# A change to a kernel

A Trainium2 kernel in Tile for eight cores. Each change is traced through the code before it is run; then its result is given, and at the end why.

## The inputs

From the reference program:

~~~python
D_MODEL = 2048
BATCH = 1
SEQ = 1024
DEPTH = 1
N_META = 16
D_ATTN = D_MODEL // 2
D_LRU = D_MODEL // 2
N_HEADS = 8
HEAD_DIM = D_ATTN // (2 * N_HEADS)
V_DIM = 2 * HEAD_DIM
N_LRU_BLOCKS = 8
LRU_BLOCK = D_LRU // N_LRU_BLOCKS
CONV_WIDTH = 4
LRU_C = 8.0
N_BUCKETS = 32
MAX_DISTANCE = 128
Q_BLOCK = 128
NORM_EPS = 1e-6
SUBLN_EPS = 1e-5
D_IN = 4 * D_ATTN + 2 * D_LRU
NEG_INF = -1e30
kernel_name = "hymba_diffattn_rglru_block"
_first_inputs = setup_float32
_narrow_inputs = setup_float32
~~~

The reference program's inputs, by name, type and shape, before any split over the cores:

~~~text
x: bfloat16 [1, 1024, 2048]
meta_tokens: bfloat16 [16, 2048]
rel_bias: bfloat16 [32, 8]
norm_g: bfloat16 [1, 2048]
w_in: bfloat16 [1, 2048, 6144]
conv_w: bfloat16 [1, 4, 1024]
conv_b: bfloat16 [1, 1024]
w_a: bfloat16 [1, 8, 128, 128]
b_a: bfloat16 [1, 1024]
w_x: bfloat16 [1, 8, 128, 128]
b_x: bfloat16 [1, 1024]
lru_lambda: bfloat16 [1, 1024]
lam_q1: bfloat16 [1, 64]
lam_k1: bfloat16 [1, 64]
lam_q2: bfloat16 [1, 64]
lam_k2: bfloat16 [1, 64]
subln_g: bfloat16 [1, 128]
w_out: bfloat16 [1, 2048, 2048]
final_g: bfloat16 [2048]
~~~

## The kernel

This version passes the check below.

~~~python
import math
import numpy as np
from concourse import mybir
import concourse.bass as bass
from concourse.masks import make_identity
BF = mybir.dt.bfloat16
F32 = mybir.dt.float32
ACT = mybir.ActivationFunctionType
ALU = mybir.AluOpType
AX = mybir.AxisListType
G = [list(range(8))]
W8 = ("core_a", "core_b", "hbm")
D = 2048
KT = 16
NM = 16
NT = 8
def input_shard_spec():
    return {
        "rel_bias": (None, W8),
        "conv_w": (None, None, W8),
        "conv_b": (None, W8),
        "b_a": (None, W8),
        "b_x": (None, W8),
        "lru_lambda": (None, W8),
        "w_a": (None, W8, None, None),
        "w_x": (None, W8, None, None),
        "w_out": (None, None, W8),
        "final_g": (W8,),
    }
def buckets():
    d = np.arange(128)
    big = 16 + (np.log(np.maximum(d, 1).astype(np.float32) / np.float32(16)) / np.float32(math.log(8.0)) * np.float32(16)).astype(np.int32)
    return np.where(d < 16, d, np.minimum(big, 31))
def kernel(tc, ins, outs):
    nc = tc.nc
    out = outs[0]
    x = ins["x"][0]
    from contextlib import ExitStack
    es = ExitStack()
    with es:
        cst = es.enter_context(tc.sbuf_pool(name="cst", bufs=1))
        wk = es.enter_context(tc.sbuf_pool(name="wk", bufs=2))
        ps = es.enter_context(tc.psum_pool(name="ps", bufs=4))
        att_all = [cst.tile([128, 8, 128], BF, name=f"att_all{j}") for j in range(NT)]
        CH = [(0, 2), (2, 5), (5, 8)]
        rec_all = [cst.tile([128, 8, (b - a) * 128], BF, name=f"rec_all{i}") for i, (a, b) in enumerate(CH)]
        z_all = [cst.tile([128, 8, 129], F32, name=f"z_all{j}") for j in range(NT)]
        cc = es.enter_context(tc.collective(replica_groups=G, shared_outs=[t[:] for t in att_all + rec_all + z_all], sems=19))
        sems = list(cc.sems)
        def allgather(dst, src):
            s = sems.pop()
            inc = cc.remote_dma_broadcast_einops(dst[:], src, remote_sem=s, repeat="R p f -> S p R f")
            cc.wait_inc(s, inc, acquire=[dst[:]])
        es.enter_context(tc.manual_schedule(engines={mybir.EngineType.PE, mybir.EngineType.SP, mybir.EngineType.Pool}))
        ident = cst.tile([128, 128], BF, name="ident")
        make_identity(nc, ident[:])
        identf = cst.tile([128, 128], F32, name="identf")
        make_identity(nc, identf[:])
        anti = cst.tile([128, 128], BF, name="anti")
        nc.gpsimd.memset(anti[:], 0.0)
        nc.gpsimd.affine_select(out=anti[:], in_=anti[:], compare_op=ALU.not_equal, fill=1.0, base=-127,
                                pattern=[[1, 128]], channel_multiplier=1)
        ones = cst.tile([128, 128], F32, name="ones")
        nc.vector.memset(ones[:], 1.0)
        mhalf = cst.tile([128, 1], F32, name="mhalf")
        nc.vector.memset(mhalf[:], -0.5)
        xts = {}
        def load_x(j):
            t = wk.tile([128, D], BF, name="xt", bufs=5)
            nc.sync.dma_start(out=t[:], in_=x[j * 128:(j + 1) * 128, :])
            xts[j] = t
        wt = cst.tile([128, KT, 6, 128], BF, name="wt")
        wv = ins["w_in"][0].rearrange("(k p) (s c) -> p k s c", p=128, s=6)
        def load_w(s):
            nc.sync.dma_start(out=wt[:, :, s, :], in_=wv[:, :, s, bass.ds(pid * 128, 128)])
        pr = cst.tile([24, 128], BF, name="pr")
        xm = wk.tile([128, D], BF, name="xt", bufs=5)
        lams = cst.tile([128, 4, 64], BF, name="lams")
        rb_row = cst.tile([1, 32], BF, name="rb_row")
        wa = cst.tile([128, 2, 128], BF, name="wa")
        nc.scalar.dma_start(out=xm[0:NM, :], in_=ins["meta_tokens"][:, :])
        nc.scalar.dma_start(out=pr[0:16, :], in_=ins["norm_g"][0].rearrange("(k p) -> k p", p=128))
        nc.scalar.dma_start(out=rb_row[:], in_=ins["rel_bias"][:, :].rearrange("a b -> b a"))
        load_x(0)
        load_x(1)
        pid = nc.sync.partition_id()
        load_w(1)
        load_w(0)
        load_x(2)
        load_x(3)
        load_x(4)
        load_w(2)
        load_w(3)
        load_w(4)
        load_w(5)
        nc.gpsimd.dma_start(out=pr[16:20, :], in_=ins["conv_w"][0])
        for i, n in enumerate(["conv_b", "b_a", "b_x", "lru_lambda"]):
            nc.gpsimd.dma_start(out=pr[20 + i:21 + i, :], in_=ins[n][:, :])
        nc.gpsimd.dma_start(out=wa[:, 0, :], in_=ins["w_a"][0, 0])
        nc.gpsimd.dma_start(out=wa[:, 1, :], in_=ins["w_x"][0, 0])
        sg_row = cst.tile([1, 128], BF, name="sg_row")
        nc.sync.dma_start(out=sg_row[:], in_=ins["subln_g"][:, :])
        for i, n in enumerate(["lam_q1", "lam_k1", "lam_q2", "lam_k2"]):
            nc.sync.dma_start(out=lams[:, i, :], in_=ins[n][0].partition_broadcast(128))
        rb = cst.tile([1, 32], F32, name="rb")
        nc.gpsimd.tensor_copy(rb[:], rb_row[:])
        nc.gpsimd.tensor_scalar(rb[:], rb[:], rb[:, 31:32], None, ALU.subtract)
        rtab = cst.tile([1, 367], BF, name="rtab")
        nc.gpsimd.memset(rtab[:], 0.0)
        nc.gpsimd.memset(rtab[:, 240:367], -1e30)
        bk = buckets()
        for bi in range(31):
            ds_ = np.nonzero(bk == bi)[0]
            lo, hi = 239 - int(ds_[-1]), 240 - int(ds_[0])
            nc.gpsimd.tensor_copy(rtab[:, lo:hi], rb[:, bi:bi + 1].to_broadcast([1, hi - lo]))
        bwin = cst.tile([128, 240], BF, name="bwin")
        rsrc = rtab[:]
        nc.gpsimd.dma_start(out=bwin[:], in_=bass.AP(rsrc.tensor, rsrc.offset, [[rsrc.ap[0][0], 1], [1, 128], [1, 240]]))
        prg = ps.tile([128, 16], BF, name="bk")
        nc.tensor.transpose(prg[:], pr[0:16, :], ident[0:16, 0:16])
        gcol = cst.tile([128, KT], F32, name="gcol")
        nc.vector.tensor_copy(gcol[:], prg[:])
        def fold_g(s, ns=1, eng=None):
            for k in range(KT):
                w_ = wt[:, k, s:s + ns, :]
                (eng or nc.vector).tensor_scalar(w_, w_, gcol[:, k:k + 1], None, ALU.mult)
        hT = cst.tile([128, KT, 1040], BF, name="hT")
        rs = cst.tile([128, NT + 1, 4], F32, name="rs")
        RB = cst.tile([128, 1040], F32, name="RB")
        junk = cst.tile([128, D // 2], BF, name="junk")
        def transp(src, n, col, early):
            for g in range(2):
                tp = ps.tile([128, 8, 128], BF, name="bk") if not early else ps.tile([128, 16, 128], BF, name="s", bufs=2)
                for i in range(8):
                    k = g * 8 + i
                    nc.tensor.transpose(tp[:, i, 0:n], src[0:n, k * 128:(k + 1) * 128], ident[0:n, 0:n])
                dst = hT[:, g * 8:(g + 1) * 8, col:col + n]
                if g == 0:
                    nc.scalar.copy(dst, tp[:, 0:8, 0:n])
                else:
                    nc.vector.tensor_copy(dst, tp[:, 0:8, 0:n])
        dgs = {}
        def stats(src, n, i):
            ss, r = rs[0:n, i, 0:1], rs[0:n, i, 1:2]
            for q in range(2):
                sc, acc = src[0:n, q * 1024:(q + 1) * 1024], rs[0:n, i, 2 + q:3 + q]
                nc.scalar.activation(junk[0:n, :], sc, ACT.Square, accum_out=acc)
            nc.vector.tensor_tensor(ss, rs[0:n, i, 2:3], rs[0:n, i, 3:4], ALU.add)
            nc.vector.tensor_scalar(ss, ss, 1.0 / D, 1e-6, ALU.mult, ALU.add)
            yield 2
            nc.gpsimd.tensor_tensor(r, ss, mhalf[0:n, :], ALU.pow)
            nc.vector.tensor_scalar(rs[0:n, i, 2:3], r, 0.5, None, ALU.mult)
            dg = wk.tile([128, 128], F32, name="dg", bufs=3)
            nc.vector.tensor_scalar(dg[0:n, 0:n], identf[0:n, 0:n], r, None, ALU.mult)
            dgs[i] = dg
        def rowb(n, i, col):
            dg = dgs[i]
            bp = ps.tile([128, n], F32, name="bk")
            nc.tensor.matmul(bp[:], lhsT=ones[0:n, :], rhs=dg[0:n, 0:n], start=True, stop=True)
            nc.scalar.copy(RB[:, col:col + n], bp[:])
        kT = cst.tile([128, 1040], BF, name="kT")
        qT = cst.tile([128, 1024], BF, name="qT")
        V = cst.tile([128, NT, 128], BF, name="V")
        Vm = cst.tile([NM, 128], BF, name="Vm")
        SG = cst.tile([128, NT, 128], BF, name="SG")
        uT = cst.tile([128, 3 + 1040], BF, name="uT")
        nc.vector.memset(uT[:, 0:3], 0.0)
        def proj_T(s, c0, n, evac, pre=None):
            p = ps.tile([128, n], F32, name="bk")
            for k in range(KT):
                nc.tensor.matmul(p[:], lhsT=wt[:, k, s, :], rhs=hT[:, k, c0:c0 + n], start=k == 0, stop=k == KT - 1)
                if k == 7:
                    yield
            if pre:
                pre()
            evac(p)
        def proj_vg(j):
            p = ps.tile([128, 256], F32, name="bk")
            for k in range(KT):
                nc.tensor.matmul(p[:], lhsT=hT[:, k, NM + j * 128:NM + (j + 1) * 128], rhs=wt[:, k, 2:4, :], start=k == 0, stop=k == KT - 1)
            nc.vector.tensor_scalar(V[:, j, :], p[:, 0:128], rs[:, j, 1:2], None, ALU.mult)
            tg = wk.tile([128, 128], F32, name="tg")
            nc.scalar.activation(tg[:], p[:, 128:256], ACT.Tanh, scale=rs[:, j, 2:3])
            nc.vector.scalar_tensor_tensor(SG[:, j, :], tg[:], 1.0, p[:, 128:256], ALU.add, ALU.mult)
        def proj_vmeta():
            p = ps.tile([NM, 128], F32, name="bk")
            for k in range(KT):
                nc.tensor.matmul(p[:], lhsT=hT[:, k, 0:NM], rhs=wt[:, k, 2, :], start=k == 0, stop=k == KT - 1)
            nc.vector.tensor_scalar(Vm[:], p[:], rs[0:NM, NT, 1:2], None, ALU.mult)
        hprev = [None]
        hs, gls = {}, {}
        def lru_a(ci):
            a0, b0 = CH[ci]
            s0 = 0 if ci == 0 else NM + a0 * 128
            s1 = NM + b0 * 128
            n = s1 - s0
            cv = wk.tile([128, 400], F32, name="cv", bufs=1)[:, 0:n]
            cvb = wk.tile([128, 400], BF, name="cvb")[:, 0:n]
            nc.scalar.activation(cv, uT[:, s0:s0 + n], ACT.Identity, scale=cw[0], bias=cb)
            nc.vector.scalar_tensor_tensor(cv, uT[:, s0 + 1:s0 + 1 + n], cw[1], cv, ALU.mult, ALU.add)
            nc.vector.scalar_tensor_tensor(cv, uT[:, s0 + 2:s0 + 2 + n], cw[2], cv, ALU.mult, ALU.add)
            nc.vector.scalar_tensor_tensor(cvb, uT[:, s0 + 3:s0 + 3 + n], cw[3], cv, ALU.mult, ALU.add)
            yield 2
            pa = ps.tile([128, n], F32, name="bk")
            nc.tensor.matmul(pa[:], lhsT=wa[:, 0, :], rhs=cvb, start=True, stop=True)
            px = ps.tile([128, n], F32, name="bk")
            nc.tensor.matmul(px[:], lhsT=wa[:, 1, :], rhs=cvb, start=True, stop=True)
            ta = wk.tile([128, 400], F32, name="ta", bufs=1)[:, 0:n]
            ti = wk.tile([128, 400], F32, name="ti", bufs=1)[:, 0:n]
            nc.scalar.activation(ta, pa[:], ACT.Tanh, scale=0.5, bias=hba)
            nc.scalar.activation(ti, px[:], ACT.Tanh, scale=0.5, bias=hbx)
            a = wk.tile([128, 400], F32, name="a", bufs=1)[:, 0:n]
            nc.scalar.activation(a, ta, ACT.Exp, scale=m4, bias=m4)
            nc.scalar.activation(ta, ta, ACT.Tanh, scale=p4, bias=p4)
            a2 = wk.tile([128, 400], F32, name="cv", bufs=1)[:, 0:n]
            nc.scalar.activation(a2, a, ACT.Square)
            nc.vector.scalar_tensor_tensor(a2, a2, 1.0, ta, ALU.add, ALU.mult)
            nc.scalar.activation(a2, a2, ACT.Sqrt)
            if ci == 0:
                nc.vector.memset(a2[:, 0:1], 1.0)
            nc.vector.scalar_tensor_tensor(ti, ti, 1.0, cvb, ALU.add, ALU.mult)
            nc.vector.scalar_tensor_tensor(ti, ti, 0.5, a2, ALU.mult, ALU.mult)
            h = wk.tile([128, 400], F32, name="hs", bufs=1)[:, 0:n]
            nc.vector.tensor_tensor_scan(h, a, ti, 0.0 if hprev[0] is None else hprev[0], ALU.mult, ALU.add)
            hl = wk.tile([128, 1], F32, name="hl")
            nc.vector.tensor_copy(hl[:], h[:, n - 1:n])
            hprev[0] = hl[:]
            yield 2
            while ci not in gls:
                yield 1
            gl = gls[ci]
            nr = (b0 - a0) * 128
            off = n - nr
            tg = wk.tile([128, 400], BF, name="tgl", bufs=1)[:, 0:nr]
            nc.scalar.activation(tg, gl, ACT.Tanh, scale=0.5)
            nc.vector.scalar_tensor_tensor(tg, tg, 1.0, gl, ALU.add, ALU.mult)
            rc = wk.tile([128, 384], BF, name="rc")[:, 0:nr]
            nc.vector.scalar_tensor_tensor(rc, h[:, off:off + nr], 0.5, tg, ALU.mult, ALU.mult)
            yield 2
            allgather(rec_all[ci], rc)
        def attention(j):
            L = 128 * (j + 1)
            N = L + NM
            split = N > 1024
            S, X = [], []
            for m in range(2):
                S.append(ps.tile([128, 1024], F32, name="s", bufs=2))
                X.append(ps.tile([128, NM], F32, name="bk") if split else None)
            segs = [([S[0][:, c:min(c + 512, N)], S[1][:, c:min(c + 512, N)]], c, min(512, N - c)) for c in range(0, min(N, 1024), 512)]
            if split:
                segs.append(([X[0][:], X[1][:]], 1024, NM))
            wc = max(0, 128 * j - 96)
            win = [(wc, N - wc, 240 - (N - wc))]
            for dst, c, w in segs:
                for m in range(2):
                    pr_ = slice(64 * m, 64 * m + 64)
                    hit = any(max(c, wc) < min(c + w, wc + ww) for wc, ww, _ in win)
                    nc.tensor.matmul(dst[m], lhsT=qT[pr_, j * 128:(j + 1) * 128], rhs=kT[pr_, c:c + w], start=True, stop=not hit)
            for wc, ww, b0 in win:
                for dst, c, w in segs:
                    lo, hi = max(c, wc), min(c + w, wc + ww)
                    if lo >= hi:
                        continue
                    for m in range(2):
                        nc.tensor.matmul(dst[m][:, lo - c:hi - c], lhsT=anti[:], rhs=bwin[:, b0 + lo - wc:b0 + hi - wc],
                                         start=False, stop=True)
            M = min(N, 1024)
            st = wk.tile([128, 16], F32, name="ast", bufs=4)
            E = []
            for m in range(2):
                nm = st[:, m:m + 1]
                nc.vector.reduce_max(nm, S[m][:, 0:M], axis=AX.X, negate=True)
                if split:
                    nc.vector.reduce_max(st[:, 4 + m:5 + m], X[m][:], axis=AX.X, negate=True)
                    nc.vector.tensor_tensor(nm, nm, st[:, 4 + m:5 + m], ALU.min)
                e = wk.tile([128, 1040], BF, name=f"e{m}")
                nc.scalar.activation(e[:, 0:M], S[m][:, 0:M], ACT.Exp, bias=nm, accum_out=st[:, 2 + m:3 + m])
                if split:
                    nc.scalar.activation(e[:, M:N], X[m][:], ACT.Exp, bias=nm, accum_out=st[:, 6 + m:7 + m])
                    nc.vector.tensor_tensor(st[:, 2 + m:3 + m], st[:, 2 + m:3 + m], st[:, 6 + m:7 + m], ALU.add)
                E.append(e)
            l1, l2 = st[:, 2:3], st[:, 3:4]
            nc.vector.reciprocal(st[:, 8:9], l2)
            nc.vector.scalar_tensor_tensor(st[:, 9:10], l1, nlam[:], st[:, 8:9], ALU.mult, ALU.mult)
            nc.vector.scalar_tensor_tensor(st[:, 10:11], l1, 1e-5, l1, ALU.mult, ALU.mult)
            P = E[0]
            nc.vector.tensor_scalar(E[1][:, 0:N], E[1][:, 0:N], st[:, 9:10], None, ALU.mult)
            nc.vector.tensor_tensor(P[:, 0:N], E[1][:, 0:N], E[0][:, 0:N], ALU.add)
            yield 4 if j < 4 else 5
            PT = wk.tile([128, NT, 128], BF, name="PT")
            PTm = wk.tile([NM, 128], BF, name="PTm")
            b = 0
            while b <= j:
                nb = min(4, j + 1 - b)
                tp = ps.tile([128, 4, 128], BF, name="bk")
                for i in range(nb):
                    nc.tensor.transpose(tp[:, i, :], P[:, NM + (b + i) * 128:NM + (b + i + 1) * 128], ident[:])
                if b == 0:
                    nc.scalar.copy(PT[:, b:b + nb, :], tp[:, 0:nb, :])
                else:
                    nc.vector.tensor_copy(PT[:, b:b + nb, :], tp[:, 0:nb, :])
                b += nb
            tp = ps.tile([NM, 128], BF, name="bk")
            nc.tensor.transpose(tp[:], P[:, 0:NM], ident[:])
            nc.vector.tensor_copy(PTm[:], tp[:])
            yield 2
            O = ps.tile([128, 128], F32, name="bk")
            for b in range(j + 1):
                nc.tensor.matmul(O[:], lhsT=PT[:, b, :], rhs=V[:, b, :], start=b == 0, stop=False)
            nc.tensor.matmul(O[:], lhsT=PTm[:], rhs=Vm[:], start=False, stop=True)
            sq = wk.tile([128, 128], BF, name="sq")
            nc.scalar.activation(sq[:], O[:], ACT.Square, accum_out=st[:, 11:12])
            nc.vector.scalar_tensor_tensor(st[:, 12:13], st[:, 11:12], 1.0 / 128, st[:, 10:11], ALU.mult, ALU.add)
            nc.gpsimd.tensor_tensor(st[:, 14:15], st[:, 12:13], mhalf[:], ALU.pow)
            nc.vector.tensor_tensor(st[:, 13:14], st[:, 14:15], rs[:, j, 1:2], ALU.mult)
            an = wk.tile([128, 128], BF, name="an")
            nc.vector.scalar_tensor_tensor(an[:], O[:], st[:, 13:14], SG[:, j, :], ALU.mult, ALU.mult)
            yield 3
            tp = ps.tile([128, 128], BF, name="bk")
            nc.tensor.transpose(tp[:], an[:], ident[:])
            at = wk.tile([128, 128], BF, name="at")
            nc.vector.tensor_scalar(at[:], tp[:], gsub[:], None, ALU.mult)
            yield 1
            allgather(att_all[j], at[:])
        wo = cst.tile([128, KT, 256], BF, name="wo")
        xs = cst.tile([128, NT, 256], BF, name="xs")
        fg = cst.tile([128, 256], BF, name="fg")
        def load_out():
            nc.sync.dma_start(out=wo[:], in_=ins["w_out"][0].rearrange("(k p) c -> p k c", p=128))
            nc.sync.dma_start(out=xs[:], in_=x.rearrange("(t p) d -> p t d", p=128)[:, :, bass.ds(pid * 256, 256)])
            nc.sync.dma_start(out=fg[:], in_=ins["final_g"][:].partition_broadcast(128))
        ops = {}
        def outproj(j):
            ci = [i for i, (a, b) in enumerate(CH) if a <= j < b][0]
            o = (j - CH[ci][0]) * 128
            p = ps.tile([128, 256], F32, name="bk")
            for r in range(8):
                nc.tensor.matmul(p[:], lhsT=rec_all[ci][:, r, o:o + 128], rhs=wo[:, 8 + r, :], start=r == 0, stop=False)
            for r in range(8):
                nc.tensor.matmul(p[:], lhsT=att_all[j][:, r, :], rhs=wo[:, r, :], start=False, stop=r == 7)
            ops[j] = p
        def outpost(j):
            p = ops[j]
            y = wk.tile([128, 256], F32, name="y")
            nc.vector.tensor_tensor(y[:], p[:], xs[:, j, :], ALU.add)
            z = wk.tile([128, 129], F32, name="z")
            sq = wk.tile([128, 256], BF, name="ysq", bufs=1)
            nc.scalar.activation(sq[:], y[:], ACT.Square, accum_out=z[:, 128:129])
            nc.vector.tensor_tensor(z[:, 0:128].bitcast(BF), y[:], fg[:], ALU.mult)
            allgather(z_all[j], z[:])
        def final(j):
            st = wk.tile([128, 2], F32, name="fst")
            zf = z_all[j][:]
            nc.vector.reduce_sum(st[:, 0:1], zf[:, :, 128], axis=AX.X)
            nc.vector.tensor_scalar(st[:, 0:1], st[:, 0:1], 1.0 / D, 1e-6, ALU.mult, ALU.add)
            nc.gpsimd.tensor_tensor(st[:, 1:2], st[:, 0:1], mhalf[:], ALU.pow)
            zz = z_all[j][:].bitcast(BF)[:, :, 0:256]
            nc.vector.tensor_scalar(zz, zz, st[:, 1:2], None, ALU.mult)
            nc.sync.dma_start(out=out[0, j * 128:(j + 1) * 128, :].rearrange("p (r c) -> p r c", r=8), in_=zz)
        secs = []
        def tick():
            for e in list(secs):
                e[1] -= 1
                if e[1] <= 0:
                    try:
                        e[1] = next(e[0]) or 1
                    except StopIteration:
                        secs.remove(e)
        def begin(gen, key):
            secs.append([gen, next(gen) or 1, key])
        def need(key):
            while any(e[2] == key for e in secs):
                tick()
        def unit(gen):
            for _ in gen:
                tick()
            tick()
        def cols(ci, meta):
            a, b = CH[ci]
            return (0 if ci == 0 and meta else NM + a * 128), NM + b * 128
        def X(j):
            if j not in xts:
                load_x(j)
            transp(xts[j], 128, NM + j * 128, j < 3)
            tick()
        def ST(j):
            begin(stats(xts[j], 128, j), ('s', j))
        def RBS(ci):
            for j in range(*CH[ci]):
                need(('s', j))
            if ci == 0:
                need(('s', NT))
                rowb(NM, NT, 0)
            for j in range(*CH[ci]):
                rowb(128, j, NM + j * 128)
        def U(ci):
            p0, p1 = cols(ci, True)
            unit(proj_T(4, p0, p1 - p0, lambda p: nc.vector.tensor_tensor(uT[:, 3 + p0:3 + p1], p[:], RB[:, p0:p1], ALU.mult)))
            begin(lru_a(ci), ('l', ci))
        def GL(ci):
            c0, c1 = cols(ci, False)
            gl = wk.tile([128, 384], BF, name="gl", bufs=1)[:, 0:c1 - c0]
            gls[ci] = gl
            unit(proj_T(5, c0, c1 - c0, lambda p: nc.vector.tensor_tensor(gl, p[:], RB[:, c0:c1], ALU.mult)))
        def K(ci):
            p0, p1 = cols(ci, True)
            unit(proj_T(1, p0, p1 - p0, lambda p: nc.vector.tensor_tensor(kT[:, p0:p1], p[:], RB[:, p0:p1], ALU.mult), lambda: RBS(ci)))
        def Q(ci):
            c0, c1 = cols(ci, False)
            unit(proj_T(0, c0, c1 - c0, lambda p: nc.vector.scalar_tensor_tensor(
                qT[:, c0 - NM:c1 - NM], p[:], 0.125, RB[:, c0:c1], ALU.mult, ALU.mult)))
        def VG(j):
            proj_vg(j)
            tick()
        def A(j):
            begin(attention(j), ('a', j))
        def opgen(j):
            yield 1
            outpost(j)
            yield 2
            final(j)
        def OP(j):
            need(('a', j))
            need(('l', [i for i, (a, b) in enumerate(CH) if a <= j < b][0]))
            outproj(j)
            begin(opgen(j), ('o', j))
            tick()
        transp(xm, NM, 0, True)
        begin(stats(xm, NM, NT), ('s', NT))
        X(0)
        X(1)
        ST(0)
        fold_g(0, 2)
        ST(1)
        K(0)
        X(2)
        Q(0)
        X(3)
        ST(2)
        X(4)
        ST(3)
        ST(4)
        prp = ps.tile([128, 24], BF, name="bk")
        nc.tensor.transpose(prp[:], pr[:], ident[0:24, 0:24])
        prm = cst.tile([128, 24], F32, name="prm")
        nc.vector.tensor_copy(prm[:], prp[:])
        cw = [prm[:, 16 + i:17 + i] for i in range(4)]
        cb = prm[:, 20:21]
        hb = cst.tile([128, 2], F32, name="hb")
        nc.vector.tensor_scalar(hb[:], prm[:, 21:23], 0.5, None, ALU.mult)
        hba, hbx = hb[:, 0:1], hb[:, 1:2]
        sp = cst.tile([128, 4], F32, name="sp")
        nl = prm[:, 23:24]
        nc.vector.scalar_tensor_tensor(sp[:, 0:1], nl, -1.0, nl, ALU.mult, ALU.max)
        nc.scalar.activation(sp[:, 1:2], sp[:, 0:1], ACT.Exp, scale=-1.0)
        nc.scalar.activation(sp[:, 2:3], sp[:, 1:2], ACT.Ln, bias=1.0)
        nc.vector.tensor_scalar(sp[:, 3:4], nl, -1.0, 0.0, ALU.mult, ALU.max)
        sp4 = cst.tile([128, 2], F32, name="sp4")
        nc.vector.scalar_tensor_tensor(sp4[:, 0:1], sp[:, 2:3], 1.0, sp[:, 3:4], ALU.mult, ALU.add)
        nc.vector.tensor_scalar(sp4[:, 1:2], sp4[:, 0:1], -4.0, None, ALU.mult)
        nc.vector.tensor_scalar(sp4[:, 0:1], sp4[:, 0:1], 4.0, None, ALU.mult)
        p4, m4 = sp4[:, 0:1], sp4[:, 1:2]
        fold_g(2, 2)
        K(1)
        Q(1)
        sgp = ps.tile([128, 1], BF, name="bk")
        nc.tensor.transpose(sgp[:], sg_row[:], ident[0:1, 0:1])
        gsub = cst.tile([128, 1], F32, name="gsub")
        nc.vector.tensor_scalar(gsub[:], sgp[:], 0.4, None, ALU.mult)
        lt = wk.tile([128, 2, 64], F32, name="cv", bufs=1)
        ls = cst.tile([128, 4], F32, name="ls")
        nlam = cst.tile([128, 1], F32, name="nlam")
        for i in range(2):
            nc.vector.tensor_tensor(lt[:, i, :], lams[:, 2 * i, :], lams[:, 2 * i + 1, :], ALU.mult)
        nc.vector.reduce_sum(ls[:, 0:2], lt[:], axis=AX.X)
        nc.scalar.activation(ls[:, 2:4], ls[:, 0:2], ACT.Exp)
        nc.vector.scalar_tensor_tensor(nlam[:], ls[:, 3:4], -0.2, ls[:, 2:3], ALU.add, ALU.subtract)
        proj_vmeta()
        VG(0)
        A(0)
        VG(1)
        load_x(5)
        load_x(6)
        load_x(7)
        load_out()
        VG(2)
        fold_g(4, 2)
        VG(3)
        A(1)
        VG(4)
        X(5)
        ST(5)
        A(2)
        X(6)
        ST(6)
        X(7)
        ST(7)
        K(2)
        Q(2)
        A(3)
        U(0)
        GL(0)
        A(4)
        VG(5)
        U(1)
        A(5)
        VG(6)
        GL(1)
        VG(7)
        A(6)
        U(2)
        GL(2)
        A(7)
        for j in range(8):
            OP(j)
        while secs:
            tick()
~~~

## The check

Each version is built for the chip and then run in the instruction-level simulator with its race detector on. The run must end, and the outputs must be finite and agree with the reference within bounds. A version can fail by a data race, a semaphore race, a deadlock, NaN or inf, wrong values, a read of memory that it has not written, or a refusal by the build. The simulator fills memory that was never written with NaN and refuses most reads of bytes that still belong to an earlier tile. Tile gives a tile its slot at its first write; tiles of one tag take their slots in the order in which the code first writes them, while other ready work may be reordered; a deadlock over slots is found when the kernel is built.

## Change 1, to the kernel above

~~~diff
--- before.py
+++ after.py
@@ -47,11 +47,18 @@
         z_all = [cst.tile([128, 8, 129], F32, name=f"z_all{j}") for j in range(NT)]
         cc = es.enter_context(tc.collective(replica_groups=G, shared_outs=[t[:] for t in att_all + rec_all + z_all], sems=19))
         sems = list(cc.sems)
+        clock = [0.0]
+        def mm(out, lhsT, rhs, start, stop):
+            clock[0] += max(0.07, rhs.shape[-1] * 0.000514)
+            nc.tensor.matmul(out, lhsT=lhsT, rhs=rhs, start=start, stop=stop)
+        def tr(out, in_, idn):
+            clock[0] += 0.08
+            nc.tensor.transpose(out, in_, idn)
         def allgather(dst, src):
             s = sems.pop()
             inc = cc.remote_dma_broadcast_einops(dst[:], src, remote_sem=s, repeat="R p f -> S p R f")
             cc.wait_inc(s, inc, acquire=[dst[:]])
-        es.enter_context(tc.manual_schedule(engines={mybir.EngineType.PE, mybir.EngineType.SP, mybir.EngineType.Pool}))
+        es.enter_context(tc.manual_schedule())
         ident = cst.tile([128, 128], BF, name="ident")
         make_identity(nc, ident[:])
         identf = cst.tile([128, 128], F32, name="identf")
@@ -117,7 +124,7 @@
         rsrc = rtab[:]
         nc.gpsimd.dma_start(out=bwin[:], in_=bass.AP(rsrc.tensor, rsrc.offset, [[rsrc.ap[0][0], 1], [1, 128], [1, 240]]))
         prg = ps.tile([128, 16], BF, name="bk")
-        nc.tensor.transpose(prg[:], pr[0:16, :], ident[0:16, 0:16])
+        tr(prg[:], pr[0:16, :], ident[0:16, 0:16])
         gcol = cst.tile([128, KT], F32, name="gcol")
         nc.vector.tensor_copy(gcol[:], prg[:])
         def fold_g(s, ns=1, eng=None):
@@ -133,7 +140,7 @@
                 tp = ps.tile([128, 8, 128], BF, name="bk") if not early else ps.tile([128, 16, 128], BF, name="s", bufs=2)
                 for i in range(8):
                     k = g * 8 + i
-                    nc.tensor.transpose(tp[:, i, 0:n], src[0:n, k * 128:(k + 1) * 128], ident[0:n, 0:n])
+                    tr(tp[:, i, 0:n], src[0:n, k * 128:(k + 1) * 128], ident[0:n, 0:n])
                 dst = hT[:, g * 8:(g + 1) * 8, col:col + n]
                 if g == 0:
                     nc.scalar.copy(dst, tp[:, 0:8, 0:n])
@@ -145,31 +152,31 @@
             for q in range(2):
                 sc, acc = src[0:n, q * 1024:(q + 1) * 1024], rs[0:n, i, 2 + q:3 + q]
                 nc.scalar.activation(junk[0:n, :], sc, ACT.Square, accum_out=acc)
+            yield 2.5
             nc.vector.tensor_tensor(ss, rs[0:n, i, 2:3], rs[0:n, i, 3:4], ALU.add)
             nc.vector.tensor_scalar(ss, ss, 1.0 / D, 1e-6, ALU.mult, ALU.add)
-            yield 2
+            yield 0.3
             nc.gpsimd.tensor_tensor(r, ss, mhalf[0:n, :], ALU.pow)
-            nc.vector.tensor_scalar(rs[0:n, i, 2:3], r, 0.5, None, ALU.mult)
+            yield 1.0
             dg = wk.tile([128, 128], F32, name="dg", bufs=3)
             nc.vector.tensor_scalar(dg[0:n, 0:n], identf[0:n, 0:n], r, None, ALU.mult)
             dgs[i] = dg
         def rowb(n, i, col):
             dg = dgs[i]
             bp = ps.tile([128, n], F32, name="bk")
-            nc.tensor.matmul(bp[:], lhsT=ones[0:n, :], rhs=dg[0:n, 0:n], start=True, stop=True)
+            mm(bp[:], lhsT=ones[0:n, :], rhs=dg[0:n, 0:n], start=True, stop=True)
             nc.scalar.copy(RB[:, col:col + n], bp[:])
         kT = cst.tile([128, 1040], BF, name="kT")
         qT = cst.tile([128, 1024], BF, name="qT")
-        V = cst.tile([128, NT, 128], BF, name="V")
+        VG2 = cst.tile([128, NT, 2, 128], BF, name="VG2")
         Vm = cst.tile([NM, 128], BF, name="Vm")
-        SG = cst.tile([128, NT, 128], BF, name="SG")
         uT = cst.tile([128, 3 + 1040], BF, name="uT")
         nc.vector.memset(uT[:, 0:3], 0.0)
-        def proj_T(s, c0, n, evac, pre=None):
+        def projT(s, c0, n, evac, pre=None):
             p = ps.tile([128, n], F32, name="bk")
             for k in range(KT):
-                nc.tensor.matmul(p[:], lhsT=wt[:, k, s, :], rhs=hT[:, k, c0:c0 + n], start=k == 0, stop=k == KT - 1)
-                if k == 7:
+                mm(p[:], lhsT=wt[:, k, s, :], rhs=hT[:, k, c0:c0 + n], start=k == 0, stop=k == KT - 1)
+                if k % 4 == 3 and k < KT - 1:
                     yield
             if pre:
                 pre()
@@ -177,66 +184,78 @@
         def proj_vg(j):
             p = ps.tile([128, 256], F32, name="bk")
             for k in range(KT):
-                nc.tensor.matmul(p[:], lhsT=hT[:, k, NM + j * 128:NM + (j + 1) * 128], rhs=wt[:, k, 2:4, :], start=k == 0, stop=k == KT - 1)
-            nc.vector.tensor_scalar(V[:, j, :], p[:, 0:128], rs[:, j, 1:2], None, ALU.mult)
-            tg = wk.tile([128, 128], F32, name="tg")
-            nc.scalar.activation(tg[:], p[:, 128:256], ACT.Tanh, scale=rs[:, j, 2:3])
-            nc.vector.scalar_tensor_tensor(SG[:, j, :], tg[:], 1.0, p[:, 128:256], ALU.add, ALU.mult)
+                mm(p[:], lhsT=hT[:, k, NM + j * 128:NM + (j + 1) * 128], rhs=wt[:, k, 2:4, :], start=k == 0, stop=k == KT - 1)
+                if k % 8 == 7 and k < KT - 1:
+                    yield
+            nc.vector.tensor_scalar(VG2[:, j, :, :], p[:], rs[:, j, 1:2], None, ALU.mult)
+            tg = wk.tile([128, 128], BF, name="tg")
+            nc.scalar.activation(tg[:], VG2[:, j, 1, :], ACT.Tanh, scale=0.5)
+            nc.vector.scalar_tensor_tensor(VG2[:, j, 1, :], tg[:], 1.0, VG2[:, j, 1, :], ALU.add, ALU.mult)
         def proj_vmeta():
             p = ps.tile([NM, 128], F32, name="bk")
             for k in range(KT):
-                nc.tensor.matmul(p[:], lhsT=hT[:, k, 0:NM], rhs=wt[:, k, 2, :], start=k == 0, stop=k == KT - 1)
+                mm(p[:], lhsT=hT[:, k, 0:NM], rhs=wt[:, k, 2, :], start=k == 0, stop=k == KT - 1)
             nc.vector.tensor_scalar(Vm[:], p[:], rs[0:NM, NT, 1:2], None, ALU.mult)
         hprev = [None]
         hs, gls = {}, {}
         def lru_a(ci):
             a0, b0 = CH[ci]
+            yield 0.5
+            while any(e[2] == ('l', ci - 1) for e in secs):
+                yield 0.5
             s0 = 0 if ci == 0 else NM + a0 * 128
             s1 = NM + b0 * 128
             n = s1 - s0
             cv = wk.tile([128, 400], F32, name="cv", bufs=1)[:, 0:n]
             cvb = wk.tile([128, 400], BF, name="cvb")[:, 0:n]
             nc.scalar.activation(cv, uT[:, s0:s0 + n], ACT.Identity, scale=cw[0], bias=cb)
+            yield 0.9
             nc.vector.scalar_tensor_tensor(cv, uT[:, s0 + 1:s0 + 1 + n], cw[1], cv, ALU.mult, ALU.add)
             nc.vector.scalar_tensor_tensor(cv, uT[:, s0 + 2:s0 + 2 + n], cw[2], cv, ALU.mult, ALU.add)
+            yield 1.2
             nc.vector.scalar_tensor_tensor(cvb, uT[:, s0 + 3:s0 + 3 + n], cw[3], cv, ALU.mult, ALU.add)
-            yield 2
+            yield 0.8
             pa = ps.tile([128, n], F32, name="bk")
-            nc.tensor.matmul(pa[:], lhsT=wa[:, 0, :], rhs=cvb, start=True, stop=True)
+            mm(pa[:], lhsT=wa[:, 0, :], rhs=cvb, start=True, stop=True)
             px = ps.tile([128, n], F32, name="bk")
-            nc.tensor.matmul(px[:], lhsT=wa[:, 1, :], rhs=cvb, start=True, stop=True)
+            mm(px[:], lhsT=wa[:, 1, :], rhs=cvb, start=True, stop=True)
+            yield 0.4
             ta = wk.tile([128, 400], F32, name="ta", bufs=1)[:, 0:n]
             ti = wk.tile([128, 400], F32, name="ti", bufs=1)[:, 0:n]
             nc.scalar.activation(ta, pa[:], ACT.Tanh, scale=0.5, bias=hba)
             nc.scalar.activation(ti, px[:], ACT.Tanh, scale=0.5, bias=hbx)
+            yield 1.0
             a = wk.tile([128, 400], F32, name="a", bufs=1)[:, 0:n]
             nc.scalar.activation(a, ta, ACT.Exp, scale=m4, bias=m4)
             nc.scalar.activation(ta, ta, ACT.Tanh, scale=p4, bias=p4)
-            a2 = wk.tile([128, 400], F32, name="cv", bufs=1)[:, 0:n]
-            nc.scalar.activation(a2, a, ACT.Square)
-            nc.vector.scalar_tensor_tensor(a2, a2, 1.0, ta, ALU.add, ALU.mult)
-            nc.scalar.activation(a2, a2, ACT.Sqrt)
-            if ci == 0:
-                nc.vector.memset(a2[:, 0:1], 1.0)
             nc.vector.scalar_tensor_tensor(ti, ti, 1.0, cvb, ALU.add, ALU.mult)
-            nc.vector.scalar_tensor_tensor(ti, ti, 0.5, a2, ALU.mult, ALU.mult)
-            h = wk.tile([128, 400], F32, name="hs", bufs=1)[:, 0:n]
-            nc.vector.tensor_tensor_scan(h, a, ti, 0.0 if hprev[0] is None else hprev[0], ALU.mult, ALU.add)
-            hl = wk.tile([128, 1], F32, name="hl")
-            nc.vector.tensor_copy(hl[:], h[:, n - 1:n])
-            hprev[0] = hl[:]
-            yield 2
+            yield 1.0
             while ci not in gls:
-                yield 1
+                yield 0.5
             gl = gls[ci]
             nr = (b0 - a0) * 128
             off = n - nr
             tg = wk.tile([128, 400], BF, name="tgl", bufs=1)[:, 0:nr]
             nc.scalar.activation(tg, gl, ACT.Tanh, scale=0.5)
+            a2 = wk.tile([128, 400], F32, name="cv", bufs=1)[:, 0:n]
+            nc.vector.tensor_tensor(a2, a, a, ALU.mult)
+            nc.vector.scalar_tensor_tensor(a2, a2, 1.0, ta, ALU.add, ALU.mult)
+            yield 1.2
+            nc.scalar.activation(a2, a2, ACT.Sqrt)
             nc.vector.scalar_tensor_tensor(tg, tg, 1.0, gl, ALU.add, ALU.mult)
+            yield 2.0
+            if ci == 0:
+                nc.vector.memset(a2[:, 0:1], 1.0)
+            nc.vector.scalar_tensor_tensor(ti, ti, 0.5, a2, ALU.mult, ALU.mult)
+            h = wk.tile([128, 400], F32, name="hs", bufs=1)[:, 0:n]
+            nc.vector.tensor_tensor_scan(h, a, ti, 0.0 if hprev[0] is None else hprev[0], ALU.mult, ALU.add)
+            yield 1.0
+            hl = wk.tile([128, 1], F32, name="hl")
+            nc.vector.tensor_copy(hl[:], h[:, n - 1:n])
+            hprev[0] = hl[:]
             rc = wk.tile([128, 384], BF, name="rc")[:, 0:nr]
             nc.vector.scalar_tensor_tensor(rc, h[:, off:off + nr], 0.5, tg, ALU.mult, ALU.mult)
-            yield 2
+            yield 0.9
             allgather(rec_all[ci], rc)
         def attention(j):
             L = 128 * (j + 1)
@@ -255,38 +274,46 @@
                 for m in range(2):
                     pr_ = slice(64 * m, 64 * m + 64)
                     hit = any(max(c, wc) < min(c + w, wc + ww) for wc, ww, _ in win)
-                    nc.tensor.matmul(dst[m], lhsT=qT[pr_, j * 128:(j + 1) * 128], rhs=kT[pr_, c:c + w], start=True, stop=not hit)
+                    mm(dst[m], lhsT=qT[pr_, j * 128:(j + 1) * 128], rhs=kT[pr_, c:c + w], start=True, stop=not hit)
             for wc, ww, b0 in win:
                 for dst, c, w in segs:
                     lo, hi = max(c, wc), min(c + w, wc + ww)
                     if lo >= hi:
                         continue
                     for m in range(2):
-                        nc.tensor.matmul(dst[m][:, lo - c:hi - c], lhsT=anti[:], rhs=bwin[:, b0 + lo - wc:b0 + hi - wc],
+                        mm(dst[m][:, lo - c:hi - c], lhsT=anti[:], rhs=bwin[:, b0 + lo - wc:b0 + hi - wc],
                                          start=False, stop=True)
+            yield 0.3
             M = min(N, 1024)
+            f = N / 1040
             st = wk.tile([128, 16], F32, name="ast", bufs=4)
-            E = []
+            E = [wk.tile([128, 1040], BF, name=f"e{m}") for m in range(2)]
             for m in range(2):
                 nm = st[:, m:m + 1]
                 nc.vector.reduce_max(nm, S[m][:, 0:M], axis=AX.X, negate=True)
                 if split:
                     nc.vector.reduce_max(st[:, 4 + m:5 + m], X[m][:], axis=AX.X, negate=True)
                     nc.vector.tensor_tensor(nm, nm, st[:, 4 + m:5 + m], ALU.min)
-                e = wk.tile([128, 1040], BF, name=f"e{m}")
+                if m == 0:
+                    yield 0.2 + 1.1 * f
+            for m in range(2):
+                nm = st[:, m:m + 1]
+                e = E[m]
                 nc.scalar.activation(e[:, 0:M], S[m][:, 0:M], ACT.Exp, bias=nm, accum_out=st[:, 2 + m:3 + m])
                 if split:
                     nc.scalar.activation(e[:, M:N], X[m][:], ACT.Exp, bias=nm, accum_out=st[:, 6 + m:7 + m])
+            yield 0.9 + 2.2 * f
+            if split:
+                for m in range(2):
                     nc.vector.tensor_tensor(st[:, 2 + m:3 + m], st[:, 2 + m:3 + m], st[:, 6 + m:7 + m], ALU.add)
-                E.append(e)
             l1, l2 = st[:, 2:3], st[:, 3:4]
             nc.vector.reciprocal(st[:, 8:9], l2)
             nc.vector.scalar_tensor_tensor(st[:, 9:10], l1, nlam[:], st[:, 8:9], ALU.mult, ALU.mult)
-            nc.vector.scalar_tensor_tensor(st[:, 10:11], l1, 1e-5, l1, ALU.mult, ALU.mult)
             P = E[0]
             nc.vector.tensor_scalar(E[1][:, 0:N], E[1][:, 0:N], st[:, 9:10], None, ALU.mult)
             nc.vector.tensor_tensor(P[:, 0:N], E[1][:, 0:N], E[0][:, 0:N], ALU.add)
-            yield 4 if j < 4 else 5
+            nc.vector.scalar_tensor_tensor(st[:, 10:11], l1, 1e-5, l1, ALU.mult, ALU.mult)
+            yield 0.9 + 1.0 * f
             PT = wk.tile([128, NT, 128], BF, name="PT")
             PTm = wk.tile([NM, 128], BF, name="PTm")
             b = 0
@@ -294,33 +321,36 @@
                 nb = min(4, j + 1 - b)
                 tp = ps.tile([128, 4, 128], BF, name="bk")
                 for i in range(nb):
-                    nc.tensor.transpose(tp[:, i, :], P[:, NM + (b + i) * 128:NM + (b + i + 1) * 128], ident[:])
+                    tr(tp[:, i, :], P[:, NM + (b + i) * 128:NM + (b + i + 1) * 128], ident[:])
                 if b == 0:
                     nc.scalar.copy(PT[:, b:b + nb, :], tp[:, 0:nb, :])
                 else:
                     nc.vector.tensor_copy(PT[:, b:b + nb, :], tp[:, 0:nb, :])
                 b += nb
             tp = ps.tile([NM, 128], BF, name="bk")
-            nc.tensor.transpose(tp[:], P[:, 0:NM], ident[:])
+            tr(tp[:], P[:, 0:NM], ident[:])
             nc.vector.tensor_copy(PTm[:], tp[:])
-            yield 2
+            yield 1.0
             O = ps.tile([128, 128], F32, name="bk")
             for b in range(j + 1):
-                nc.tensor.matmul(O[:], lhsT=PT[:, b, :], rhs=V[:, b, :], start=b == 0, stop=False)
-            nc.tensor.matmul(O[:], lhsT=PTm[:], rhs=Vm[:], start=False, stop=True)
+                mm(O[:], lhsT=PT[:, b, :], rhs=VG2[:, b, 0, :], start=b == 0, stop=False)
+            mm(O[:], lhsT=PTm[:], rhs=Vm[:], start=False, stop=True)
+            yield 0.3
             sq = wk.tile([128, 128], BF, name="sq")
             nc.scalar.activation(sq[:], O[:], ACT.Square, accum_out=st[:, 11:12])
+            yield 0.6
             nc.vector.scalar_tensor_tensor(st[:, 12:13], st[:, 11:12], 1.0 / 128, st[:, 10:11], ALU.mult, ALU.add)
-            nc.gpsimd.tensor_tensor(st[:, 14:15], st[:, 12:13], mhalf[:], ALU.pow)
-            nc.vector.tensor_tensor(st[:, 13:14], st[:, 14:15], rs[:, j, 1:2], ALU.mult)
+            nc.gpsimd.tensor_tensor(st[:, 13:14], st[:, 12:13], mhalf[:], ALU.pow)
+            yield 1.2
             an = wk.tile([128, 128], BF, name="an")
-            nc.vector.scalar_tensor_tensor(an[:], O[:], st[:, 13:14], SG[:, j, :], ALU.mult, ALU.mult)
-            yield 3
+            nc.vector.scalar_tensor_tensor(an[:], O[:], st[:, 13:14], VG2[:, j, 1, :], ALU.mult, ALU.mult)
+            yield 0.7
             tp = ps.tile([128, 128], BF, name="bk")
-            nc.tensor.transpose(tp[:], an[:], ident[:])
+            tr(tp[:], an[:], ident[:])
+            yield 0.4
             at = wk.tile([128, 128], BF, name="at")
             nc.vector.tensor_scalar(at[:], tp[:], gsub[:], None, ALU.mult)
-            yield 1
+            yield 0.5
             allgather(att_all[j], at[:])
         wo = cst.tile([128, KT, 256], BF, name="wo")
         xs = cst.tile([128, NT, 256], BF, name="xs")
@@ -335,9 +365,9 @@
             o = (j - CH[ci][0]) * 128
             p = ps.tile([128, 256], F32, name="bk")
             for r in range(8):
-                nc.tensor.matmul(p[:], lhsT=rec_all[ci][:, r, o:o + 128], rhs=wo[:, 8 + r, :], start=r == 0, stop=False)
+                mm(p[:], lhsT=rec_all[ci][:, r, o:o + 128], rhs=wo[:, 8 + r, :], start=r == 0, stop=False)
             for r in range(8):
-                nc.tensor.matmul(p[:], lhsT=att_all[j][:, r, :], rhs=wo[:, r, :], start=False, stop=r == 7)
+                mm(p[:], lhsT=att_all[j][:, r, :], rhs=wo[:, r, :], start=False, stop=r == 7)
             ops[j] = p
         def outpost(j):
             p = ops[j]
@@ -347,6 +377,7 @@
             sq = wk.tile([128, 256], BF, name="ysq", bufs=1)
             nc.scalar.activation(sq[:], y[:], ACT.Square, accum_out=z[:, 128:129])
             nc.vector.tensor_tensor(z[:, 0:128].bitcast(BF), y[:], fg[:], ALU.mult)
+            yield 1.2
             allgather(z_all[j], z[:])
         def final(j):
             st = wk.tile([128, 2], F32, name="fst")
@@ -354,23 +385,27 @@
             nc.vector.reduce_sum(st[:, 0:1], zf[:, :, 128], axis=AX.X)
             nc.vector.tensor_scalar(st[:, 0:1], st[:, 0:1], 1.0 / D, 1e-6, ALU.mult, ALU.add)
             nc.gpsimd.tensor_tensor(st[:, 1:2], st[:, 0:1], mhalf[:], ALU.pow)
+            yield 1.0
             zz = z_all[j][:].bitcast(BF)[:, :, 0:256]
             nc.vector.tensor_scalar(zz, zz, st[:, 1:2], None, ALU.mult)
             nc.sync.dma_start(out=out[0, j * 128:(j + 1) * 128, :].rearrange("p (r c) -> p r c", r=8), in_=zz)
         secs = []
         def tick():
             for e in list(secs):
-                e[1] -= 1
-                if e[1] <= 0:
+                while e[1] <= clock[0]:
                     try:
-                        e[1] = next(e[0]) or 1
+                        e[1] = clock[0] + next(e[0])
                     except StopIteration:
                         secs.remove(e)
+                        break
+        def skip():
+            clock[0] = max(clock[0], min(e[1] for e in secs))
+            tick()
         def begin(gen, key):
-            secs.append([gen, next(gen) or 1, key])
+            secs.append([gen, clock[0] + next(gen), key])
         def need(key):
             while any(e[2] == key for e in secs):
-                tick()
+                skip()
         def unit(gen):
             for _ in gen:
                 tick()
@@ -395,30 +430,29 @@
                 rowb(128, j, NM + j * 128)
         def U(ci):
             p0, p1 = cols(ci, True)
-            unit(proj_T(4, p0, p1 - p0, lambda p: nc.vector.tensor_tensor(uT[:, 3 + p0:3 + p1], p[:], RB[:, p0:p1], ALU.mult)))
+            unit(projT(4, p0, p1 - p0, lambda p: nc.vector.tensor_tensor(uT[:, 3 + p0:3 + p1], p[:], RB[:, p0:p1], ALU.mult)))
             begin(lru_a(ci), ('l', ci))
         def GL(ci):
             c0, c1 = cols(ci, False)
             gl = wk.tile([128, 384], BF, name="gl", bufs=1)[:, 0:c1 - c0]
             gls[ci] = gl
-            unit(proj_T(5, c0, c1 - c0, lambda p: nc.vector.tensor_tensor(gl, p[:], RB[:, c0:c1], ALU.mult)))
+            unit(projT(5, c0, c1 - c0, lambda p: nc.vector.tensor_tensor(gl, p[:], RB[:, c0:c1], ALU.mult)))
         def K(ci):
             p0, p1 = cols(ci, True)
-            unit(proj_T(1, p0, p1 - p0, lambda p: nc.vector.tensor_tensor(kT[:, p0:p1], p[:], RB[:, p0:p1], ALU.mult), lambda: RBS(ci)))
+            unit(projT(1, p0, p1 - p0, lambda p: nc.vector.tensor_tensor(kT[:, p0:p1], p[:], RB[:, p0:p1], ALU.mult), lambda: RBS(ci)))
         def Q(ci):
             c0, c1 = cols(ci, False)
-            unit(proj_T(0, c0, c1 - c0, lambda p: nc.vector.scalar_tensor_tensor(
+            unit(projT(0, c0, c1 - c0, lambda p: nc.vector.scalar_tensor_tensor(
                 qT[:, c0 - NM:c1 - NM], p[:], 0.125, RB[:, c0:c1], ALU.mult, ALU.mult)))
         def VG(j):
-            proj_vg(j)
-            tick()
+            unit(proj_vg(j))
         def A(j):
             begin(attention(j), ('a', j))
         def opgen(j):
-            yield 1
-            outpost(j)
-            yield 2
-            final(j)
+            yield 0.3
+            yield from outpost(j)
+            yield 3.5
+            yield from final(j)
         def OP(j):
             need(('a', j))
             need(('l', [i for i, (a, b) in enumerate(CH) if a <= j < b][0]))
@@ -441,7 +475,7 @@
         ST(3)
         ST(4)
         prp = ps.tile([128, 24], BF, name="bk")
-        nc.tensor.transpose(prp[:], pr[:], ident[0:24, 0:24])
+        tr(prp[:], pr[:], ident[0:24, 0:24])
         prm = cst.tile([128, 24], F32, name="prm")
         nc.vector.tensor_copy(prm[:], prp[:])
         cw = [prm[:, 16 + i:17 + i] for i in range(4)]
@@ -464,7 +498,7 @@
         K(1)
         Q(1)
         sgp = ps.tile([128, 1], BF, name="bk")
-        nc.tensor.transpose(sgp[:], sg_row[:], ident[0:1, 0:1])
+        tr(sgp[:], sg_row[:], ident[0:1, 0:1])
         gsub = cst.tile([128, 1], F32, name="gsub")
         nc.vector.tensor_scalar(gsub[:], sgp[:], 0.4, None, ALU.mult)
         lt = wk.tile([128, 2, 64], F32, name="cv", bufs=1)
@@ -514,4 +548,4 @@
         for j in range(8):
             OP(j)
         while secs:
-            tick()
+            skip()
~~~

### Trace

1. Hunks in diff order.
   - `clock`, `mm`, `tr`: wrappers that issue the same PE instruction and add an estimated time.
   - `tc.manual_schedule()` loses its `engines=` set.
   - `stats`: yields 2.5, 0.3, 1.0; the half-scale column `rs[...,2:3]` is no longer rewritten.
   - `V` and `SG` become `VG2` [128, 8, 2, 128].
   - `projT` yields after k = 3, 7, 11; `proj_vg` yields after k = 7.
   - `lru_a`: waits for the previous chunk; many yields; tags `cv`, `ta`, `ti`, `a`, `hs`, `tgl`, `gl`, `bk`.
   - `attention`: finer yields; `e0`/`e1`, `bk`, `st` column 13.
   - `outpost` and `final` become generators, used through `yield from`.
   - `tick`, `skip`, `begin`, `need` run on the clock.

2. Operands. `VG2[:, j, :, :]` takes `p[:]` times `rs[:, j, 1:2]`; half 1 then goes through Tanh at scale 0.5 and (tanh+1)·g. Before, tanh had scale r/2 and r was multiplied in later through column 13, so the algebra agrees. Column 13 is now the pow result, written by Pool from SBUF to SBUF, which is legal. `O` reads half 0, written by `VG(b)` for b ≤ j before `A(j)`'s O stage. `tensor_tensor(a2, a, a)` has both inputs in SBUF at the same partitions. No value fault here.

3. Meaning of the schedule call. The old call named PE, SP and Pool. The new one names none, and the yields are now spread to arrange ACT and DVE order as well, so ACT and DVE also follow code order. Question: does any instruction on DVE wait for a slot whose release needs a later DVE instruction? Candidates are tags with few buffers: `gl` (1), `s` (2), `bk` (4), `dg` (3).

4. Clock rule. `e[1] = clock[0] + next(e[0])` reads the clock before the stage, so normally one stage runs per tick once its delay has passed. Costs: a 384-column matmul is 0.1974 (0.7895 per four), a 256-column one 0.1316, a transpose 0.08.

5. `dg`: `K(0)` needs NT, 0, 1; `K(1)` needs 2, 3, 4; `K(2)` needs 5, 6, 7. Three slots each time, read by `rowb` before the next set is begun. Closed.

6. `s`: the Exp instructions of `A(j)` are emitted two stages after `begin`. After `A(0)`, `VG(1)` has two ticks at about +1.35 and +2.40; the delays are 0.3 and 0.35, so they are emitted there. After `A(5)` come `VG(6)`, `GL(1)` and `VG(7)`; after `A(6)` come `U(2)` and `GL(2)`, four ticks each. S tiles are released in code order before the next `A`. Closed.

7. `bk`, busiest place up to `GL(2)`: in `K(2)` `p`, O of `A(2)` and the `an` transpose of `A(1)` are live, and `rowb` takes a fourth with its copy emitted at once. At `U(1)`, O of `A(3)`, `pa`, `px` and `p` make four. Nothing takes a fifth there. Closed for this stretch.

8. `gl`, bufs=1: `gl = wk.tile([128, 384], BF, name="gl", bufs=1)`. Its first write is the DVE evacuation at the end of `GL(ci)`. Its readers, in `lru_a(ci)`, are `nc.scalar.activation(tg, gl, ACT.Tanh, scale=0.5)` and, one stage later on DVE, `scalar_tensor_tensor(tg, tg, 1.0, gl, ...)`. Question: has chunk ci−1 emitted both before the evacuation of `GL(ci)`? Times below have zero at `A(0)`.

9. Chunk 0 against `GL(1)`. `lru_a(0)` begins about 26.1 after `U(0)`. Its cv stage runs at 26.6, the STT pair at 27.7, cvb at 30.2, `pa`/`px` at 31.7, tanh at 33.1, exp at 34.7. In `VG(6)` the two ticks (37.7 and 39.2) emit the tanh of gl, then the DVE read. `GL(1)` evacuates at about 42.8. Closed for this pair.

10. Chunk 1 against `GL(2)`. `lru_a(1)` begins after `U(1)` but loops on `while any(e[2] == ('l', ci - 1) for e in secs)`. Chunk 0 still needs scan (about 42.0), `rc` (43.9) and allgather (second tick of `VG(7)`, about 44.95). Only at that last tick does chunk 1 emit its first cv instruction. Seven further resumptions are needed to reach the DVE read of gl: two STTs, cvb, `pa`/`px`, tanh, exp, tanh of gl, then Sqrt with the STT on `tg`.

11. Ticks remaining before the evacuation of `GL(2)`: four in `U(2)` (about 47.5, 48.8, 49.55, 50.3) and three inside `GL(2)` (51.5, 52.4, 53.2), because its last tick comes after `evac(p)`. That is seven, so none may be missed. The STT pair goes at 47.5 and cvb at 48.8 with `yield 0.8`. The next tick is 0.7895 later and misses; `pa`/`px` go at 50.3, tanh at 51.5 with `yield 1.0`, a miss at 52.4, exp at 53.2. At the evacuation (about 54.0) even the tanh of gl is not emitted.

12. Robustness of that count. The scan of chunk 0 is close: it is due 2.0 after its Sqrt stage, and two ticks of `GL(1)` plus 0.42 of O matmuls give 1.999. If it had run there, chunk 1 would start one tick earlier, at 43.9: STTs 44.95, cvb 47.5, `pa`/`px` 48.8, tanh 49.55, exp 51.5, tanh of gl 53.2. The DVE read of gl would still follow the evacuation. The result does not hang on the rounding.

13. Consequence. DVE order is: evacuation of `GL(2)` into the second tile's successor (`gl` for chunk 2), and later the STT that reads `gl` of chunk 1. The evacuation needs the single slot, released only after that STT. The STT is behind the evacuation on DVE. This is a cycle of one queue and one slot. In the earlier version DVE was outside the manual set, so the ready STT could be placed ahead; there the cycle was not forced.

14. Could the slot be granted anyway? Tile gives a slot at first write and its release depends on all accessors of the earlier tile, so a reader emitted later still holds it. The deadlock over slots is found when the kernel is built.

15. Remaining places. `cv`, `ta`, `ti`, `a`, `hs` with one buffer are guarded by the wait on the previous chunk, and within a chunk `a2` takes `cv` after cvb's read. `X` of `A(7)` adds two `bk` tiles beside `outproj`'s `p`; that could add another cycle but lies after the one found.

16. Weighing. Arithmetic and operands hold up. The single-buffered `gl` tile with DVE fixed in code order gives a cycle that is certain under the printed clock. The one premise is that the argumentless call covers DVE, which the change's shape supports. A slot deadlock at build is the forecast.

Verdict before the run: it deadlocks (chance of passing: 7 in 100).

### Result

The version deadlocked.

~~~text
concourse.bass_interp.DeadlockException: Deadlock detected!
Tile gl_1320 (needed by I-1357, InstTensorTensor from kernel.py::439) is waiting for a slot of tag 'gl' (without tag= or offset=, a tile's tag is its name) of pool 'wk' (bufs=1); all of that tag's slots are held by gl_1182.
Tile bk_1402 (needed by I-1403, InstMatmult from kernel.py::56) is waiting for a slot of tag 'bk' (without tag= or offset=, a tile's tag is its name) of pool 'ps' (bufs=4); all of that tag's slots are held by bk_1321, bk_1365, bk_1367, bk_1378.
If the tiles on a line above must be live at the same time, raise bufs= for their tag or give some of them another tag.
Core 0, ins I-1361, InstTensorScalarPtr from kernel.py::231 deadlocked waiting for instruction I-1357, InstTensorTensor from kernel.py::439 to start in instruction I-1361
Core 0, ins I-1398, InstTensorTensor from kernel.py::241 deadlocked waiting for instruction I-1361, InstTensorScalarPtr from kernel.py::231 to start in instruction I-1398
Core 0, ins I-1399, InstTensorScalarPtr from kernel.py::242 deadlocked waiting for instruction I-1398, InstTensorTensor from kernel.py::241 to complete in instruction I-1399
Core 0, ins I-1404, InstMatmult from kernel.py::56 deadlocked waiting for instruction I-1403, InstMatmult from kernel.py::56 to start in instruction I-1404
Core 0, ins I-1405, InstMatmult from kernel.py::56 deadlocked waiting for instruction I-1403, InstMatmult from kernel.py::56 to start in instruction I-1405
Core 0, ins I-1407, InstTensorCopy from kernel.py::326 deadlocked waiting for instruction I-1404, 
~~~

## Trying a fix

Step 13 found it: gl_1320, needed by the evacuation I-1357 of GL(2), waits for gl_1182 of chunk 1, whose DVE reader comes later in code. I-1361 and I-1398 queue behind it; bk_1321 is GL(2)'s unevacuated p. The repair must supply a second gl slot.

~~~diff
--- before.py
+++ after.py
@@ -375,6 +375,5 @@
             nc.vector.tensor_tensor(y[:], p[:], xs[:, j, :], ALU.add)
             z = wk.tile([128, 129], F32, name="z")
-            sq = wk.tile([128, 256], BF, name="ysq", bufs=1)
-            nc.scalar.activation(sq[:], y[:], ACT.Square, accum_out=z[:, 128:129])
+            nc.scalar.activation(junk[:, 0:256], y[:], ACT.Square, accum_out=z[:, 128:129])
             nc.vector.tensor_tensor(z[:, 0:128].bitcast(BF), y[:], fg[:], ALU.mult)
             yield 1.2
@@ -435,5 +434,5 @@
         def GL(ci):
             c0, c1 = cols(ci, False)
-            gl = wk.tile([128, 384], BF, name="gl", bufs=1)[:, 0:c1 - c0]
+            gl = wk.tile([128, 384], BF, name="gl", bufs=2)[:, 0:c1 - c0]
             gls[ci] = gl
             unit(projT(5, c0, c1 - c0, lambda p: nc.vector.tensor_tensor(gl, p[:], RB[:, c0:c1], ALU.mult)))
~~~

GL(2) takes chunk 0's slot, whose readers are already emitted. The slot adds 768 bytes per partition; squaring into junk returns 512 and the bf16 tg another 512, so the total stays below the passing version's. The bk count then peaks at four: X0, X1, outproj's p, and A(6)'s tp or O. A fifth through clock rounding is the main risk, a late race the smaller one. Chance of passing: 84 in 100.

The patched version passed the check.

The run confirms that a second `gl` slot closes the deadlock for the check; the patched version was not run on a chip. `GL(2)` reuses chunk 0's slot, so no order is added and no part of the change is given up. Two slots serve these three chunks because chunk 0's reads of its `gl` are emitted before the evacuation of `GL(2)`: chunk 1 emits nothing until chunk 0 has ended. The word "must" in the try is too strong: a `need(('l', 1))` before `GL(2)` would also place chunk 1's reads first, at the price of more order. The move of the square into `junk` was not tested alone, so its need is not proven. No further place to mend shows.

## Why change 1 failed

The rule is that a tile's first write waits for every use of the tile that holds its slot, also for a use later in code. The message shows the slot wait, and it shows code order on DVE: I-1361 waits for I-1357 to start and I-1398 for I-1361 to start, though neither pair shares data. Before the change the same `bufs=1` stood, but chunk 1 had fewer stages and did not wait for chunk 0 to end, so its read of `gl` was emitted in the tick of `VG(7)`, before `GL(2)`. The change moved that read behind the evacuation and, by dropping `engines=`, also bound DVE to that order.

On a chip. The build stops while the instructions are being ordered, so no program exists and nothing reaches a chip.

The trace in hindsight. The forecast was right, and by the real cause; steps 8 and 13 decided it, with the wait on the previous chunk from step 10. Step 13's comparison with the earlier version missed that there the read of `gl` already came before the evacuation in code, so that version had no such cycle even in code order.

Step 11 is false in "exp at 53.2", placed before the evacuation at 54.0: the exp stage's DVE instruction waits for that evacuation to start, so the stage came after it. The chunk lagged more than counted. The reason lies in step 4: its 0.1316 does not hold for `proj_vg`, where `rhs=wt[:, k, 2:4, :]` has a last dimension of 128, so `mm` adds 0.07 for each matmul. Step 6's ticks therefore fall at about +0.86 and +1.42, and the times of steps 9 to 12, with the near miss of 1.999 in step 12, rest on a wrong clock.

Steps 3 and 16 rested on a guess that the argumentless call covers DVE; the message's start waits settle it. Step 15's open doubt about `X` in `bk` shows up in the message as the jam on that tag, but it is no cycle of its own: the patched version keeps those X tiles and four `bk` slots, and passes.

To carry over. When a change puts further engines under code order or moves stages, check for each tag, whatever its `bufs`, the tile whose slot the next tile takes. On an engine under code order, no use of it may stand in code behind the next tile's first write on that engine, or behind an instruction that itself waits for that write.
